# A change to a kernel

A Trainium2 kernel in raw Bass. Each change is traced through the code before it is run; then its result is given, and at the end why.

## The inputs

From the reference program:

~~~python
D_MODEL = 1024
BATCH = 1
SEQ = 512
DEPTH = 2
DEC_BATCH = 8
DEC_SEQ = 8
PAST_LEN = 1024
PAGE_SIZE = 128
N_A_LAYERS = DEPTH // 2
N_B_LAYERS = DEPTH - N_A_LAYERS
D_RNN = D_MODEL
N_LRU_BLOCKS = 8
LRU_BLOCK = D_RNN // N_LRU_BLOCKS
CONV_WIDTH = 4
LRU_C = 8.0
N_HEADS = 8
HEAD_DIM = D_MODEL // (2 * N_HEADS)
V_DIM = 2 * HEAD_DIM
D_FF = 2816
ROPE_THETA = 10000.0
Q_BLOCK = 128
NORM_EPS = 1e-6
N_ADA = 9
kernel_name = "yoco_hawk_diff_attn_macaron_adaln"
~~~

The reference program's inputs, by name, type and shape:

~~~text
x_prompt: float32 [1, 512, 1024]
x_sample: float32 [8, 8, 1024]
c_prompt: float32 [1, 1024]
c_sample: float32 [8, 1024]
state_conv: float32 [1, 8, 3, 1024]
state_h: float32 [1, 8, 1024]
cache_k: float32 [80, 128, 8, 2, 64]
cache_v: float32 [80, 128, 8, 128]
page_table: int32 [8, 8]
ada_w: float32 [2, 1024, 9216]
ada_b: float32 [2, 9216]
norm_g: float32 [2, 3, 1024]
ffn_w_gu: float32 [2, 2, 1024, 5632]
ffn_w_d: float32 [2, 2, 2816, 1024]
a_w_in: float32 [1, 1024, 2048]
a_conv_w: float32 [1, 4, 1024]
a_conv_b: float32 [1, 1024]
a_w_rg: float32 [1, 8, 128, 128]
a_b_rg: float32 [1, 1024]
a_w_ig: float32 [1, 8, 128, 128]
a_b_ig: float32 [1, 1024]
a_lambda: float32 [1, 1024]
a_w_out: float32 [1, 1024, 1024]
kv_ada_w: float32 [1024, 2048]
kv_ada_b: float32 [2048]
kv_norm_g: float32 [1024]
w_kv: float32 [1024, 2048]
b_w_q: float32 [1, 1024, 1024]
b_lambda: float32 [1, 4, 64]
b_subln_g: float32 [1, 128]
b_w_o: float32 [1, 1024, 1024]
final_g: float32 [1024]
~~~

## The kernel

This version passes the check below. Parts that the changes do not touch are left out, as marked.

~~~python
from contextlib import ExitStack
import math
import numpy as np
import concourse.bass as bass
from concourse import mybir
F32 = mybir.dt.float32
F32R = mybir.dt.float32r
I32 = mybir.dt.int32
ALU = mybir.AluOpType
ACT = mybir.ActivationFunctionType
AXX = mybir.AxisListType.X
P = 128
D_MODEL = 1024
SEQ = 512
DEC_BATCH = 8
DEC_SEQ = 8
PAST_LEN = 1024
PAGE = 128
N_HEADS = 8
HEAD_DIM = 64
# ... lines 21 to 27 left out
KT = D_MODEL // P
FT = D_FF // P
S_TOK = DEC_BATCH * DEC_SEQ
T = SEQ + S_TOK
TH = T // 2
PB = SEQ - TH
NC_ = 1 + DEC_BATCH
# ... lines 35 to 39 left out
TCH = TC // 2
# ... lines 41 to 44 left out
GROUP = 4
# ... lines 46 to 53 left out
CONST = {}
# ... lines 55 to 72 left out
CREDITS = {"k_out0": 16, "k_out1": 16, "v_out0": 16, "v_out1": 16, "w_done": 2, "w_lo": 2, "s0_free": 2,
           "s1_free": 2,
           "res_tmp": 1, "h_lo": 2,
           "rg_conv": NCV, "rg_scan": 2 * NSC, "rg_gate": NGA, "gates_done": 2, "rope_done": 2, "v_turned": 1,
           "v_ready": 2, "p_ready": 1, "att_ready": 2, "tp_done": 1, "attT_ready": 1, "pv_done": 8, "o_evac": 1,
           "nmx_ready": 1, "kg_done": 2, "ss_full": 1, "sp_ready": 1, "c_ready": 1, "at_done": 1,
           "at_ready": 1, "pvs_done": 1, "os_picked": 1, "os_evac": 1}
def trunk(nc, consts, xT, page_table, ada_w, w_gu, w_d8, w_d6, w_in, w_gate, w_out, w_kv, w_q, w_o, k_cache, v_cache,
          yT, conv_out, h_out, kT_out, v_prompt, v_sample):
    plan = []
    count = {"u": 0, "norm": 0, "stat": 1, "h": 0, "res": 0, "rope": 0}
    def stage(kind, units=0, **more):
# ... lines 85 to 97 left out
        norm(sh=tile0 + 8 * chunk0, sc=tile0 + 8 * chunk0 + 8, g=CONST["norm_g"][0] + 8 * (3 * layer + 2 * which))
# ... lines 99 to 107 left out
        norm(sh=tile0, sc=tile0 + 8, g=g)
# ... lines 109 to 135 left out
    with ExitStack() as ctx:
# ... lines 137 to 146 left out
        mod_g = sb("mod_g", [P, KT, NC_])
        sg = [sb(f"sg{j}", [P, T]) for j in range(2)]
# ... lines 149 to 152 left out
        rstd = sb("rstd", [P, T])
# ... lines 154 to 169 left out
        sums = [small[:, 168:170], small[:, 170:172]]
# ... lines 171 to 214 left out
        R = region
        hh_hi, hh_lo, h_hi, h_lo = R["hh_hi"], R["hh_lo"], R["h_hi"], R["h_lo"]
# ... lines 217 to 233 left out
        ps = ctx.enter_context(nc.psum_tensor("ps", [P, 8, 512], F32))
# ... lines 235 to 239 left out
        def c(name, a=0, b=None):
            at, n = CONST[name]
            return cst[:, at + a:at + (n if b is None else b)]
# ... lines 243 to 247 left out
        ident, ones = c("ident"), c("ones")
        sems = {}
# ... lines 250 to 253 left out
        for name in ("cst_in", "x_in", "pt_in", "cond_ready", "setup_done", "setup_exp", "setup_step", "raw_full0",
                     "raw_full1", "w_hi", "out0_full", "ada_full", "pro_full", "ada_done", "ada_rows", "ada_evac",
                     "cst_late", "gate_ready", "c_zero", "os_rows", "rg_gelu", "ada_turned", "sq_full", "sq_sum",
                     "sq_last", "half_full", "res_half", "sums_full", "rstd_ready", "ln_ready", "mod_ready", "norm_t",
                     "norm_hi", "norm_lo", "norm_sv", "norm_sx", "norm_shi", "norm_s", "hh_free", "y_ready", "out_y",
                     "h_hi", "gw_full0", "gw_full1", "rope_swap", "rope_t2",
                     "kh_full0", "kh_full1", "vh_full0", "vh_full1", "sc_full", "masked",
                     "coef_ready", "att_part", "s_small", "k_full0", "k_full1", *[f"v_full{i}" for i in range(N_PAGES)],
                     "qbd_zero", "qbd_ready", "smasked", "smax", "snmx", "srs", "so_sq", "so_ln", "so_sum",
# ... lines 263 to 269 stand in the diff
            return n + CREDITS.get(name, 0)
        def credit(eng, *names):
            for name in names:
# ... lines 273 to 275 left out
        def _(sp):
# ... lines 277 to 279 left out
            def group_load(g):
                if g == 8:
                    sp.wait_ge(sems["rg_scan"], NSC * KT + CREDITS["rg_scan"])
                if g == 19:
                    sp.wait_ge(sems["ss_lo"], 1)
                    sp.wait_ge(sems["h_lo"], h_out_o + CREDITS["h_lo"])
                if g >= 2:
                    sp.wait_ge(sems["ada_done"], 1 if g == 2 else g)
                tile, full = (ada_pro, "pro_full") if g == 1 else (ada, "ada_full")
# ... lines 289 to 331 left out
                                sp.wait_ge(sems["w_done"], u0 + CREDITS["w_done"])
# ... lines 333 to 345 left out
                    sp.wait_ge(sems["w_done"], u0 + CREDITS["w_done"])
# ... lines 347 to 369 left out
                    sp.dma_start(conv_out, conv_sb[:, :, :, :]).then_inc(sems["state_out"], 16)
                    sp.dma_start(h_out, h_sb[:, :, :]).then_inc(sems["state_out"], 16)
# ... lines 372 to 374 left out
                            sp.wait_ge(sems["y_ready"], 8 * n + k + 4)
                            sp.dma_start(yT[k:k + 4, :, TH * n:TH * n + TH].rearrange("k p t -> p k t"),
                                         y[:, k:k + 4, TH * n:TH * n + TH]).then_inc(sems["out_y"], 16)
                    sp.wait_ge(sems["state_out"], 32)
                    sp.wait_ge(sems["out_y"], 64)
        @block.tensor
        def _(pe):
            credit(pe, "os_picked", "w_done", "gates_done", "v_turned", "tp_done", "pv_done", "kg_done",
                   "ss_full", "at_done", "pvs_done")
            def ada_burst(g):
                tile, full, use = (ada_pro, "pro_full", 1) if g == 1 else (ada, "ada_full", max(g, 1))
# ... lines 386 to 388 left out
                for k in range(KT):
                    for t in range(GROUP):
                        mm = pe.matmul(ps[32 * t:32 * t + 32, 4 + g % 2, 0:256], act_c[:, k, :], tile[:, t, k, :],
                                       start=(k == 0), stop=(k == KT - 1))
                mm.then_inc(sems["ada_done"], 1)
            def ada_turn(g):
                pe.wait_ge(sems["ada_rows"], g + 1)
                for t in range(2):
                    at = 256 + GROUP * NC_ * t
                    mm = pe.matmul(ps[:, 4 + g % 2, at:at + GROUP * NC_], ada_row[g % 2][:, P * t:P * t + P],
                                   c("fold"), start=True, stop=True)
                mm.then_inc(sems["ada_turned"], 1)
            def tile_products(j, half_tile, rhs_hi, rhs_lo, s, k_tiles, ready, first, done):
                for k in range(k_tiles):
                    if ready:
                        pe.wait_ge(sems[ready], first + k + 1 + CREDITS[ready])
                    whi = w_hi[j][:, k, P * half_tile:P * half_tile + P]
                    wlo = w_lo[j][:, k, P * half_tile:P * half_tile + P]
                    for n in range(2):
                        for r in (rhs_hi, rhs_lo):
                            pe.matmul(ps[:, 2 * s + n, 0:TH], whi, r[:, k, TH * n:TH * n + TH],
                                      start=(k == 0 and r is rhs_hi), stop=False)
                    for n in range(2):
                        mm = pe.matmul(ps[:, 2 * s + n, 0:TH], wlo, rhs_hi[:, k, TH * n:TH * n + TH],
                                       start=False, stop=(k == k_tiles - 1))
                mm.then_inc(sems[done], 1)
            def part(j, t, n, k, rhs_hi, rhs_lo, k_tiles, bank=None):
                cols = slice(TH * n, TH * n + TH)
                whi, wlo = w_hi[j][:, k, P * t:P * t + P], w_lo[j][:, k, P * t:P * t + P]
                out = ps[:, 2 * t + (n if bank is None else bank), 0:TH]
                pe.matmul(out, whi, rhs_hi[:, k, cols], start=(k == 0), stop=False)
                pe.matmul(out, whi, rhs_lo[:, k, cols], start=False, stop=False)
                return pe.matmul(out, wlo, rhs_hi[:, k, cols], start=False, stop=(k == k_tiles - 1))
            def first_unit(u, j, norm, sums):
                pe.wait_ge(sems["w_lo"], u + 1 + CREDITS["w_lo"])
# ... lines 424 to 429 stand in the diff
                        pe.wait_ge(sems["norm_s"], norm + 1)
                    for k in range(KT):
                        pe.wait_ge(sems["norm_lo"], 16 * norm + 8 * n + k + 1)
                        end = n == 1 and k == KT - 1
                        for t in range(2):
                            mm = part(j, t, n, k, hh_hi, hh_lo, KT)
                            if end:
                                mm.then_inc(sems["w_done" if t else "out0_full"], 1)
                ada_turn(BURSTS[u])
            def first_pair(u, norm, sums, between=None):
                if u in BURSTS:
                    ada_burst(BURSTS[u])
                pe.wait_ge(sems["w_lo"], u + 1 + CREDITS["w_lo"])
# ... lines 443 to 448 stand in the diff
                        if n == 0 and m == 1:
                            pe.wait_ge(sems["w_lo"], u + 2 + CREDITS["w_lo"])
                        if n == 1 and u in ups:
                            pe.wait_ge(sems["pair_prod"], 2 * ups[u] + m + 1)
                        elif n == 1 and u == u_kv:
                            pe.wait_ge(sems["pair_bank"], m + 1)
                            pe.wait_ge(sems["pair_v"], m + 1)
                        elif n == 1:
                            pe.wait_ge(sems["pair_bank"], 2 + 2 * m + 2)
                        if n == 1 and m == 0:
                            pe.wait_ge(sems["norm_s"], norm + 1)
                        for k in range(KT):
                            if m == 0:
                                pe.wait_ge(sems["norm_lo"], 16 * norm + 8 * n + k + 1)
                            for t in range(2):
                                mm = part(m, t, n, k, hh_hi, hh_lo, KT, bank=m)
                                if k == KT - 1 and n == 1:
                                    mm.then_inc(sems["w_done" if t else "out0_full"], 1)
# ... lines 467 to 470 left out
                        if n == 0:
                            mm.then_inc(sems["pair_full"], 1)
                    if n == 0 and u in BURSTS:
                        ada_turn(BURSTS[u])
# ... lines 475 to 489 stand in the diff
                pe.wait_ge(sems["s1_free"], u + CREDITS["s1_free"])
                for k in range(KT):
                    pe.wait_ge(sems["h_lo"], first + k + 1 + CREDITS["h_lo"])
                    for t in range(2):
                        for n in range(2):
                            mm = part(j, t, n, k, h_hi, h_lo, KT)
                        if k == KT - 1:
                            mm.then_inc(sems["w_done" if t else "out0_full"], 1)
            def products_by_half(j, first):
                for n in range(2):
                    if n == 1:
                        pe.wait_ge(sems["ss_lo"], 1)
                    for k in range(KT):
                        if n == 0:
                            pe.wait_ge(sems["h_lo"], first + k + 1 + CREDITS["h_lo"])
                        whi, wlo = w_hi[j][:, k, 0:P], w_lo[j][:, k, 0:P]
                        for w, r in ((whi, h_hi), (whi, h_lo), (wlo, h_hi)):
                            mm = pe.matmul(ps[:, n, 0:TH], w, r[:, k, TH * n:TH * n + TH],
                                           start=(k == 0 and w is whi and r is h_hi), stop=(k == KT - 1 and w is wlo))
                mm.then_inc(sems["out0_full"], 1)
            def unit(u, j, rhs_hi, rhs_lo, k_tiles, ready, first, between=None, by_half=False):
                pe.wait_ge(sems["w_lo"], u + 1 + CREDITS["w_lo"])
                if u - 2 in pairs:
                    for n in range(2):
                        pe.wait_ge(sems["s0_free"], u - 1 + n + CREDITS["s0_free"])
                        for k in range(k_tiles):
                            mm = part(j, 0, n, k, rhs_hi, rhs_lo, k_tiles)
                    mm.then_inc(sems["out0_full"], 1)
                elif by_half:
                    pe.wait_ge(sems["s0_free"], u + CREDITS["s0_free"])
                    products_by_half(j, first)
                else:
                    pe.wait_ge(sems["s0_free"], u + CREDITS["s0_free"])
                    tile_products(j, 0, rhs_hi, rhs_lo, 0, k_tiles, ready if j == 0 else None, first, "out0_full")
                if u in BURSTS:
                    ada_burst(BURSTS[u])
                if between:
                    between()
                pe.wait_ge(sems["s1_free"], u + CREDITS["s1_free"])
# ... lines 529 to 538 stand in the diff
                    .then_inc(sems["sums_full"], 1)
            def turn_v(u, m):
                pe.wait_ge(sems["s1_free"], u + 1 + CREDITS["s1_free"])
                pe.wait_ge(sems["v_ready"], m + CREDITS["v_ready"])
                raw_v = vraw[m % 2]
                for b in range(4):
                    pe.transpose(ps[:, 6, P * b:P * b + P], raw_v[:, P * b:P * b + P], ident)
# ... lines 546 to 553 stand in the diff
                ada_turn(g)
            for s in plan:
                u0, norm = s["u"], s["norm"] - 1
                sums = s["stat"] - 1
                if s["kind"] == "rglru":
                    def gates(n, j, i):
# ... lines 560 to 564 left out
                        for g in range(2):
                            for q in range(2):
                                mm = pe.matmul(ps[:, 4 + 2 * g + q, 0:TCH], gw[j][:, P * g:P * g + P],
                                               xc[j][:, TCH * q:TCH * q + TCH], start=True, stop=True)
                        mm.then_inc(sems["gates_done"], 1)
                    first_unit(u0, 0, norm, sums)
# ... lines 571 to 576 left out
                if s["kind"] in ("up", "kv", "q"):
                    after_kv = s["kind"] == "up" and s["rope"] == N_HEADS and s["row"] == 0
                    for m in range(s["units"]):
# ... lines 580 to 585 left out
                        elif s["kind"] == "kv" and m == KT - 1:
                            pe.wait_ge(sems["w_lo"], u + 1 + CREDITS["w_lo"])
                            pe.wait_ge(sems["s0_free"], u + CREDITS["s0_free"])
                            pe.wait_ge(sems["s1_free"], u + CREDITS["s1_free"])
                            for k in range(KT):
                                for t in range(2):
                                    for n in range(2):
                                        mm = part(j, t, n, k, hh_hi, hh_lo, KT)
                                    if k == KT - 1 and t == 0:
                                        mm.then_inc(sems["out0_full"], 1)
                                mm.then_inc(sems["w_done" if k == KT - 1 else "hh_free"], 1)
# ... lines 597 to 601 left out
                if s["kind"] == "down":
                    h_all = s["h"]
                    for m in range(s["units"]):
                        kt = s["k"]
                        if s["sums"] and m == s["units"] - 1:
                            unit_with_sums(u0 + m, m % 2, kt, s["stat"])
                        elif s["u"] == u_out and m == 0:
                            unit_by_k(u0, 0, h_all - kt)
# ... lines 610 to 615 stand in the diff
                        n = P * (i + 1)
                        pe.wait_ge(sems["p_ready"], t + CREDITS["p_ready"])
                        for m in range(2):
                            rows = slice(64 * m, 64 * m + 64)
                            mm = pe.matmul(ps[:, 4 + m, 0:n], oT[rows, t // 4, P * i:P * i + P], kh[j][rows, 0:n],
                                           start=True, stop=True)
                        mm.then_inc(sems["sc_full"], 1)
                    def turn(n, i, t, more):
# ... lines 624 to 627 left out
                        for b in range(i + 1):
                            mm = pe.transpose(ps[:, 6, P * b:P * b + P], att[:, P * b:P * b + P], ident)
                        mm.then_inc(sems["tp_done"], 1)
                    def weigh(h, i, j, t):
# ... lines 632 to 637 left out
                        for b in range(i + 1):
                            mm = pe.matmul(ps[:, 7, P * i:P * i + P], vh[j][:, b, :], attT[:, P * b:P * b + P],
                                           start=(b == 0), stop=(b == i))
                        mm.then_inc(sems["pv_done"], 1)
                    def page_scores(b, g):
# ... lines 643 to 645 left out
                        for h in STRIP_ORDER:
                            strip = slice(32 * (h // 2), 32 * (h // 2) + 32)
                            mm = pe.matmul(ps[strip, g, :].rearrange("p (n k) -> p n k", k=PAGE),
# ... lines 649 to 651 left out
                    def new_scores(b, t):
                        pe.wait_ge(sems["attT_ready"], t + CREDITS["attT_ready"])
                        for h in STRIP_ORDER:
                            strip = slice(32 * (h // 2), 32 * (h // 2) + 32)
                            mm = pe.matmul(ps[strip, 6, 0:S_TOK], qbd[:, P * h + strip.start:P * h + strip.stop],
# ... lines 657 to 666 left out
                    def page_outputs(b, g):
                        if g == 0:
                            pe.wait_ge(sems["at_ready"], b + 1 + CREDITS["at_ready"])
                        for p in range(4 * g, 4 * g + 4):
                            pe.wait_ge(sems[f"v_full{p}"], 16 * b + 16)
                            for q in range(4):
                                mm = pe.matmul(ps[32 * q:32 * q + 16, 2, 0:256],
# ... lines 674 to 719 left out
                    pe.wait_ge(sems["w_done"], u0 + CREDITS["w_done"])
# ... lines 721 to 734 left out
        def _(act):
# ... lines 736 to 738 left out
                act.wait_ge(sems["w_done"], u[1] - 1 + CREDITS["w_done"])
                act.activation(w_hi[j][:, :, :].rearrange("p k n -> p (k n)"), raw[j][:, :], ACT.Copy)\
                   .then_inc(sems["w_hi"], 1)
            def split_half(u, j, half):
                if half == 0:
                    act.wait_ge(sems[f"raw_full{j}"], 16 * (u // 2 + 1))
                    act.wait_ge(sems["w_done"], u - 1 + CREDITS["w_done"])
                part = slice(4 * half, 4 * half + 4)
                cols = slice(4 * 256 * half, 4 * 256 * half + 4 * 256)
# ... lines 748 to 763 left out
            def square(st, k):
                act.wait_ge(sems["sq_sum"], 8 * st + k)
                act.activation(sg[k % 2][:, :], x[:, k, :], ACT.Square).then_inc(sems["sq_full"], 1)
            def square_half(st, n):
# ... lines 768 to 773 stand in the diff
                act.activation(cols, ps[:, 6 + n, 0:TH], ACT.Ln, scale=1.0 / D_MODEL, bias=eps_x)\
                   .then_inc(sems["ln_ready"], 1)
                act.wait_ge(sems["ln_ready"], 2 * st + n + 1)
                act.activation(cols, cols, ACT.Exp, scale=-0.5).then_inc(sems["rstd_ready"], 1)
            def norm_hi(s, n, k):
                i = 8 * n + k
                cols = slice(TH * n, SEQ if n else TH)
# ... lines 781 to 789 stand in the diff
                        act.wait_ge(sems["w_done"], s["u"] + CREDITS["w_done"])
                    norm_hi(s, 0, k)
                    if k == (4 if s["u"] in pairs else 3) and sums:
                        statistics(sums, 1)
                    if s["u"] in pairs and not freed and k in (3, 5):
                        split_half(s["u"] + 1, 1, (k - 3) // 2)
            def pair_gate(u, m, n):
                if n == 0:
                    act.wait_ge(sems["pair_full"], 2 * pairs[u] + m + 1)
                else:
                    act.wait_ge(sems["out0_full"], u + m + 1)
                act.activation(sg[1 - n][:, TH * m:TH * m + TH], ps[:, m, 0:TH], ACT.Silu)\
                   .then_inc(sems["s0_free" if n else "pair_gate"], 1)
            def pair_hi(u, m, n):
                if n == 0:
                    act.wait_ge(sems["pair_prod"], 2 * ups[u] + m + 1)
                else:
                    act.wait_ge(sems["s1_free"], u + m + 1 + CREDITS["s1_free"])
                act.activation(h_hi[:, m, TH * n:TH * n + TH], sg[1 - n][:, TH * m:TH * m + TH], ACT.Copy)\
                   .then_inc(sems["h_hi" if n else "pair_hi"], 1)
            def pair_rope(u, m, n):
                kv = u == u_kv
                for t in range(1 if kv else 2):
# ... lines 813 to 816 left out
                        act.wait_ge(sems["w_done" if t else "out0_full"], count("w_done" if t else "out0_full", u + m + 1))
                        act.wait_ge(sems["pair_rope"], (m if kv else 2 + 2 * m + t) + 1)
                    to, part = (swapped, m) if kv else ((q_swapped, q_a)[m], t)
# ... lines 820 to 825 left out
                        act.wait_ge(sems["w_done"], u + m + 1 + CREDITS["w_done"])
                    act.activation(vraw[m][:, TH * n:TH * n + TH], ps[:, 2 + m, 0:TH], ACT.Copy)\
                       .then_inc(sems["s1_free" if n else "pair_v"], 1)
# ... lines 829 to 842 left out
            act.wait_ge(sems["sq_sum"], 1)
# ... lines 844 to 853 left out
            for at, s in enumerate(plan):
                u0, h0 = s["u"], s["h"]
# ... lines 856 to 862 stand in the diff
                        if u0 in BURSTS:
                            ada_rows(BURSTS[u0])
# ... lines 865 to 868 left out
                    if after_kv:
                        act.wait_ge(sems["v_ready"], KT + CREDITS["v_ready"])
                        store_v(KT - 1)
                if s["kind"] == "up":
# ... lines 873 to 884 left out
                        act.wait_ge(sems["h_lo"], h0 + 2 + CREDITS["h_lo"])
                    for i in range(1 if u0 in pairs else 0, s["units"] // 2):
                        for j in range(2):
                            u, h = u0 + 2 * i + j, h0 + 2 * i + j
                            look_ahead(u0, i, j)
                            act.wait_ge(sems["out0_full"], u + 1)
                            act.wait_ge(sems["s1_free"], u - 1 + CREDITS["s1_free"])
                            act.activation(halves(sg[j][:, :]), slot(0), ACT.Silu).then_inc(sems["s0_free"], 1)
                            if u in BURSTS and u not in firsts:
                                ada_rows(BURSTS[u])
                            act.wait_ge(sems["s1_free"], u + 1 + CREDITS["s1_free"])
                            act.activation(h_hi[:, 2 * i + j, :], hf[j][:, :], ACT.Copy).then_inc(sems["h_hi"], 1)
                if s["kind"] == "down":
                    if "loaded" in s:
                        act.wait_ge(sems["v_used"], N_PAGES * DEC_BATCH)
                    def squares(u, k):
                        act.wait_ge(sems["s0_free"], u + 1 + CREDITS["s0_free"])
                        square(s["stat"], k)
                        if k < KT - 2:
                            act.wait_ge(sems["s1_free"], u + 1 + CREDITS["s1_free"])
                            square(s["stat"], k + 1)
                    for m in range(s["units"]):
                        u = u0 + m
                        if not (s["last"] and m == s["units"] - 1):
                            look_ahead(u0, m // 2, m % 2)
                        if u in BURSTS:
                            ada_rows(BURSTS[u])
# ... lines 912 to 922 stand in the diff
                            statistics(s["stat"], 1)
                if s["kind"] == "rglru":
                    def conv_in(n):
                        u = u0 + n
                        act.wait_ge(sems["out0_full"], u + 1)
# ... lines 928 to 930 left out
                        act.activation(seq_cols(xp, S0 + PADS, DEC_SEQ), by_seq(ps[:, 1, PB:TH]), ACT.Copy)\
                           .then_inc(sems["s0_free"], 1)
                    def square_y(n):
                        u = u0 + n
                        act.wait_ge(sems["w_done"], u + 1 + CREDITS["w_done"])
                        act.wait_ge(sems["s1_free"], u + CREDITS["s1_free"])
                        act.activation(halves(gv[:, 0:T]), slot(1), ACT.Square).then_inc(sems["rg_gelu"], 1)
# ... lines 938 to 962 left out
                        act.activation(h_hi[:, n, :], hf[j][:, :], ACT.Copy).then_inc(sems["h_hi"], 1)
# ... lines 964 to 1018 left out
                                act.wait_ge(sems["w_done"], u + 1 + CREDITS["w_done"])
                                act.wait_ge(sems["v_turned"], 2 * i + j - 1 + CREDITS["v_turned"])
                                act.activation(halves(vraw[j][:, :]), slot(1), ACT.Copy).then_inc(sems["s1_free"], 1)
# ... lines 1022 to 1070 left out
                        act.activation(h_hi[:, h, 0:SEQ], oT[:, h, 0:SEQ], ACT.Copy).then_inc(sems["h_hi"], 1)
# ... lines 1072 to 1102 left out
        def _(dve):
# ... lines 1104 to 1176 left out
            def split_unit(u, j):
                dve.wait_ge(sems["w_hi"], u + 1)
                dve.wait_ge(sems["w_done"], u - 1 + CREDITS["w_done"])
# ... lines 1180 to 1182 left out
            def ada_bias(g):
# ... lines 1184 to 1186 left out
                dve.tensor_tensor(mods[:, 8 * g:8 * g + 8, :].rearrange("p (q t) n -> p q t n", t=2), turned,
                                  bias.unsqueeze(3).to_broadcast([P, GROUP, 2, NC_]),
                                  ALU.add).then_inc(sems["ada_evac"], 1)
# ... lines 1190 to 1196 stand in the diff
                dve.wait_ge(sems["ada_evac"], s["sc"] // 8 + 1)
                dve.scalar_tensor_tensor(
                    mod_a[:, :, :], mods[:, s["sc"]:s["sc"] + 8, :], 1.0,
                    cst[:, s["g"]:s["g"] + 8].unsqueeze(2).to_broadcast([P, 8, NC_]), ALU.add, ALU.mult)\
                    .then_inc(sems["mod_ready"], 1)
                dve.wait_ge(sems["mod_ready"], s["norm"] + 1)
            def norm_gain(s, n, k):
                i = 8 * n + k
                cols = slice(TH * n, SEQ if n else TH)
                dve.scalar_tensor_tensor(ring[i % 4][:, 0:cols.stop - cols.start], x[:, k, cols], mod_a[:, k, 0:1],
                                         rstd[:, cols], ALU.mult, ALU.mult).then_inc(sems["norm_t"], 1)
            def norm_low(s, n, k):
                i = 8 * n + k
                cols = slice(TH * n, SEQ if n else TH)
                dve.wait_ge(sems["norm_hi"], 16 * s["norm"] + i + 1)
                dve.scalar_tensor_tensor(hh_lo[:, k, cols], ring[i % 4][:, 0:cols.stop - cols.start],
                                         mods[:, s["sh"] + k, 0:1], hh_hi[:, k, cols].bitcast(F32), ALU.add,
# ... lines 1214 to 1219 stand in the diff
                dve.wait_ge(sems["rstd_ready"], 2 * s["stat"] - 1)
                for k in range(2):
                    norm_gain(s, 0, k)
                for k in range(2, KT):
                    if k >= 4:
                        dve.wait_ge(sems["norm_lo"], 16 * s["norm"] + k - 3)
                    norm_gain(s, 0, k)
                    norm_low(s, 0, k - 2)
                for k in range(KT - 2, KT):
                    norm_low(s, 0, k)
            def pair_prod(u, m, n):
                if n == 0:
                    dve.wait_ge(sems["pair_gate"], 2 * ups[u] + m + 1)
                else:
                    dve.wait_ge(sems["w_done"], u + m + 1 + CREDITS["w_done"])
                    dve.wait_ge(sems["s0_free"], u + m + 1 + CREDITS["s0_free"])
                both = sg[1 - n][:, TH * m:TH * m + TH]
                dve.tensor_tensor(both, both, ps[:, 2 + m, 0:TH], ALU.mult)\
                   .then_inc(sems["s1_free" if n else "pair_prod"], 1)
            def pair_bank(u, m, n):
                kv = u == u_kv
                for t in range(1 if kv else 2):
# ... lines 1242 to 1245 left out
                    cols = slice(TH * n, TH * n + TH)
# ... lines 1247 to 1250 left out
            def pair_turn(u, m, n):
                kv = u == u_kv
                for t in range(1 if kv else 2):
                    half = m if kv else 2 + 2 * m + t
                    whole = m if kv else N_HEADS + 2 * m + t
                    cols = slice(TH * n, TH * n + TH)
                    out = rk[m][:, cols] if kv else oT[:, 2 * m + t, cols]
                    swap, part = (swapped, m) if kv else ((q_swapped, q_a)[m], t)
# ... lines 1259 to 1272 left out
                        dve.wait_ge(sems["s1_free" if t else "s0_free"], count("s1_free" if t else "s0_free", u + m + 1))
# ... lines 1274 to 1280 left out
            def norm_second(s):
                norm, sh = s["norm"], s["sh"]
                by_k = s_mod.rearrange("p (k c) -> p k c", k=KT)
                by_kb = s_mod.rearrange("p (k b c) -> p k b c", k=KT, b=DEC_BATCH)
                dve.wait_ge(sems["rstd_ready"], 2 * s["stat"])
# ... lines 1286 to 1291 left out
                dve.tensor_tensor(by_kb, by_kb, mods[:, sh:sh + 8, 1:NC_].unsqueeze(3).to_broadcast(
                    [P, KT, DEC_BATCH, DEC_SEQ]), ALU.add).then_inc(sems["norm_sx"], 1)
                norm_gain(s, 1, 0)
                norm_gain(s, 1, 1)
                dve.wait_ge(sems["norm_sx"], norm + 1)
                dve.wait_ge(sems["norm_shi"], norm + 1)
                dve.tensor_tensor(hh_lo[:, :, SEQ:T], by_k, hh_hi[:, :, SEQ:T].bitcast(F32), ALU.subtract)\
                   .then_inc(sems["norm_s"], 1)
                norm_low(s, 1, 0)
                for k in range(2, KT):
                    norm_gain(s, 1, k)
                    norm_low(s, 1, k - 1)
                    if k == 3 and s["u"] in pairs:
                        pair_out(s["u"], 0, 0)
                norm_low(s, 1, KT - 1)
            clear_sums()
            for k in range(KT - 1):
                add_square(0, k)
            for g in range(2):
# ... lines 1311 to 1326 stand in the diff
                dve.tensor_tensor(by_seq(r_tmp), by_seq(ps[:, 2 * t + 1, PB:TH]),
                                  mod_g[:, k, 1:NC_].unsqueeze(2).to_broadcast([P, DEC_BATCH, DEC_SEQ]),
                                  ALU.mult).then_inc(sems["res_tmp"], 1)
# ... lines 1330 to 1335 stand in the diff
                dve.scalar_tensor_tensor(halves(a[:, :]), slot(t), scale, halves(c("cos")), ALU.mult, ALU.mult)\
                   .then_inc(sems["s1_free" if t else "s0_free"], 1)
                dve.scalar_tensor_tensor(b[:, :], swap[:, :], scale, c("sin"), ALU.mult, ALU.mult)\
                   .then_inc(sems["rope_t2"], 1)
                dve.wait_ge(sems["rope_t2"], r + 1)
                dve.tensor_tensor(out, a[:, :], b[:, :], ALU.add).then_inc(sems["rope_done"], 1)
# ... lines 1342 to 1346 left out
                dve.tensor_copy(vts[j][:, :], ps[0:S_TOK, 7, 0:P]).then_inc(sems["v_ready"], 1)
            gates_set = 0
# ... lines 1349 to 1356 stand in the diff
                    if u0 in pairs:
                        if u0 in BURSTS:
# ... lines 1359 to 1370 stand in the diff
                        split_unit(u0 + 2, 0)
                        pair_prod(u0, 1, 1)
                    for i in range(1 if u0 in pairs else 0, s["units"] // 2):
                        for j in range(2):
                            u, h = u0 + 2 * i + j, h0 + 2 * i + j
                            split_unit(u + 1, 1 - j)
                            dve.wait_ge(sems["w_done"], u + 1 + CREDITS["w_done"])
                            dve.wait_ge(sems["s0_free"], u + 1 + CREDITS["s0_free"])
                            dve.wait_ge(sems["h_lo"], h - 1 + CREDITS["h_lo"])
                            dve.tensor_tensor(halves(hf[j][:, :]), halves(sg[j][:, :]), slot(1), ALU.mult)\
                               .then_inc(sems["s1_free"], 1)
                            if u in BURSTS:
                                ada_bias(BURSTS[u])
                if s["kind"] == "down":
                    if "loaded" in s:
                        dve.wait_ge(sems["v_used"], N_PAGES * DEC_BATCH)
                    if s["gate"]:
                        tile, half = s["gate"]
                        dve.wait_ge(sems["ada_evac"], tile // 8 + 1)
                        gates_set += 1
                        dve.tensor_scalar(mod_g[:, :, :], mods[:, tile:tile + 8, :], half, None, ALU.mult)\
                            .then_inc(sems["gate_ready"], 1)
                        dve.wait_ge(sems["gate_ready"], gates_set)
                    if s["sums"]:
                        clear_sums()
                    for m in range(s["units"]):
                        u = u0 + m
                        if not (s["last"] and m == s["units"] - 1):
# ... lines 1399 to 1409 stand in the diff
                    dve.wait_ge(sems["cst_late"], 16)
                    dve.memset(xp[:, 0:PADS], 0.0).then_inc(sems["rg_pad"], 1)
                    dve.wait_ge(sems["rg_pad"], 1)
                    def conv(n, j):
# ... lines 1414 to 1417 left out
                        dve.wait_ge(sems["s0_free"], u + 1 + CREDITS["s0_free"])
# ... lines 1419 to 1446 left out
                                                 ALU.mult).then_inc(sems["s1_free"], 1)
                        dve.wait_ge(sems["s1_free"], u + 1 + CREDITS["s1_free"])
# ... lines 1449 to 1475 left out
                        dve.wait_ge(sems["h_lo"], h0 + n - 1 + CREDITS["h_lo"])
# ... lines 1477 to 1639 left out
                    pool.wait_ge(sems["h_hi"], count("h_hi", h + m + 1))
# ... lines 1641 to 1644 left out
                    low.then_inc(sems["h_lo"], 1)
# ... lines 1646 to 1675 left out
                        pool.wait_ge(sems["h_hi"], h0 + h + 1)
                        pool.tensor_tensor(h_lo[:, h, 0:SEQ], oT[:, h, 0:SEQ], h_hi[:, h, 0:SEQ].bitcast(F32),
                                           ALU.subtract).then_inc(sems["h_lo"], 1)
# ... lines 1679 to 1681 left out
    half = HEAD_DIM // 2
# ... lines 1683 to 1767 left out
~~~

## The check

Each version is built for the chip and then run in the instruction-level simulator with its race detector on. The run must end, and the outputs must be finite and agree with the reference within bounds. A version can fail by a data race, a semaphore race, a deadlock, NaN or inf, wrong values, a read of memory that it has not written, or a refusal by the build. The simulator fills memory that was never written with NaN and refuses most reads of bytes that still belong to an earlier tile.

## Change 1, to the kernel above

~~~diff
--- before.py
+++ after.py
@@ -263,7 +263,7 @@
                      "so_rs", "so_n", "ss_sq", "ss_sum", "ss_ln", "ss_rs", "ss_n", "ss_hi", "ss_lo", "v_used",
                      "pair_full", "pair_gate", "pair_prod", "pair_hi", "pair_swap", "pair_bank", "pair_t2",
                      "pair_rope", "pair_v",
-                     "state_out",
+                     "state_out", "sq6_full", "sq6_sum",
                      "rg_pad", *CREDITS):
             sem(name)
         def count(name, n):
@@ -424,6 +424,7 @@
                 pe.wait_ge(sems["s0_free"], u + CREDITS["s0_free"])
                 pe.wait_ge(sems["s1_free"], u + CREDITS["s1_free"])
                 ada_burst(BURSTS[u])
+                acc_sums(sums, 1)
                 last_sums(sums, 1)
                 for n in range(2):
                     if n == 1:
@@ -443,6 +444,7 @@
                 pe.wait_ge(sems["s0_free"], u + CREDITS["s0_free"])
                 pe.wait_ge(sems["s1_free"], u + CREDITS["s1_free"])
                 if sums:
+                    acc_sums(sums, 1)
                     last_sums(sums, 1)
                 for n in range(2):
                     for m in range(2):
@@ -475,15 +477,16 @@
             def unit_with_sums(u, j, kt, st):
                 pe.wait_ge(sems["w_lo"], u + 1 + CREDITS["w_lo"])
                 pe.wait_ge(sems["s0_free"], u + CREDITS["s0_free"])
-                tile_products(j, 0, h_hi, h_lo, 0, kt, None, 0, "out0_full")
-                pe.wait_ge(sems["s1_free"], u + CREDITS["s1_free"])
                 for n in range(2):
-                    for k in range(kt):
-                        mm = part(j, 1, n, k, h_hi, h_lo, kt)
-                        if n == 1 and k == kt - 2:
-                            acc_sums(st)
-                    mm.then_inc(sems["w_done" if n else "half_full"], 1)
-                last_sums(st, 0)
+                    for t in range(2):
+                        if (n, t) == (0, 1):
+                            pe.wait_ge(sems["s1_free"], u + CREDITS["s1_free"])
+                        for k in range(kt):
+                            mm = part(j, t, n, k, h_hi, h_lo, kt)
+                            if (n, t, k) == (1, 0, kt - 2):
+                                acc_sums(st, 0)
+                                last_sums(st, 0)
+                        mm.then_inc(sems[("out0_full", "w_done")[t] if n else "half_full"], 1)
             def unit_by_k(u, j, first):
                 pe.wait_ge(sems["w_lo"], u + 1 + CREDITS["w_lo"])
                 pe.wait_ge(sems["s0_free"], u + CREDITS["s0_free"])
@@ -529,10 +532,12 @@
                 tile_products(j, 1, rhs_hi, rhs_lo, 1, k_tiles, None, 0, "w_done")
                 if u in BURSTS:
                     ada_turn(BURSTS[u])
-            def acc_sums(st):
-                pe.wait_ge(sems["sq_sum"], 8 * st + 8)
-                for n in range(2):
-                    pe.matmul(ps[:, 6 + n, 0:TH], ones, rstd[:, TH * n:TH * n + TH], start=True, stop=False)
+            def acc_sums(st, n):
+                if st and n == 0:
+                    pe.wait_ge(sems["sq6_sum"], st)
+                else:
+                    pe.wait_ge(sems["sq_sum"], 8 * st + 8)
+                pe.matmul(ps[:, 6 + n, 0:TH], ones, rstd[:, TH * n:TH * n + TH], start=True, stop=False)
             def last_sums(st, n):
                 pe.wait_ge(sems["sq_last"], 2 * st + n + 1)
                 pe.matmul(ps[:, 6 + n, 0:TH], ones, sg[1][:, TH * n:TH * n + TH], start=False, stop=True)\
@@ -546,8 +551,8 @@
                 pe.transpose(ps[0:S_TOK, 7, 0:P], raw_v[:, SEQ:T], ident).then_inc(sems["v_turned"], 1)
             pe.wait_ge(sems["cst_in"], 16)
             pe.wait_ge(sems["cond_ready"], 1)
-            acc_sums(0)
             for n in range(2):
+                acc_sums(0, n)
                 last_sums(0, n)
             for g in range(2):
                 ada_burst(g)
@@ -610,6 +615,7 @@
                         else:
                             unit(u0 + m, m % 2, h_hi, h_lo, kt, "h_lo", h_all - kt, by_half=("loaded" in s and m == 0))
                     if s["last"]:
+                        acc_sums(s["stat"], 1)
                         last_sums(s["stat"], 1)
                 if s["kind"] == "attention":
                     def scores(i, j, t):
@@ -768,6 +774,10 @@
                 act.wait_ge(sems["sq_sum"], 8 * st + KT - 1)
                 cols = slice(TH * n, TH * n + TH)
                 act.activation(sg[1][:, cols], x[:, KT - 1, cols], ACT.Square).then_inc(sems["sq_last"], 1)
+            def square_six(st, n):
+                act.wait_ge(sems["sq_sum"], 8 * st + KT - 1)
+                cols = slice(TH * n, TH * n + TH)
+                act.activation(sg[0][:, cols], x[:, KT - 2, cols], ACT.Square).then_inc(sems["sq6_full"], 1)
             def statistics(st, n):
                 act.wait_ge(sems["sums_full"], 2 * st + n + 1)
                 cols = rstd[:, TH * n:TH * n + TH]
@@ -781,9 +791,9 @@
                 act.wait_ge(sems["norm_t"], 16 * s["norm"] + i + 1)
                 act.activation(hh_hi[:, k, cols], ring[i % 4][:, 0:cols.stop - cols.start], ACT.Identity,
                                bias=mods[:, s["sh"] + k, 0:1]).then_inc(sems["norm_hi"], 1)
-            def norm_first(s, sums, freed):
+            def norm_first(s, sums, freed, blocks=range(KT)):
                 act.wait_ge(sems["ada_evac"], s["sh"] // 8 + 1)
-                for k in range(KT):
+                for k in blocks:
                     if freed and k < KT - 1:
                         act.wait_ge(sems["hh_free"], k + 1)
                     elif freed:
@@ -856,7 +866,7 @@
                 if s["kind"] == "norm":
                     after_kv = at and plan[at - 1]["kind"] == "kv"
                     if not after_kv:
-                        norm_first(s, s["stat"] - 1, False)
+                        norm_first(s, s["stat"] - 1, False, range(2, KT) if at else range(KT))
                     elif u0 in pairs:
                         split_unit((u0 // 2, u0 + 1), 1)
                     if u0 in pairs:
@@ -912,11 +922,18 @@
                         if s["sums"]:
                             if m == s["units"] - 1:
                                 act.preload_act_table_set("natural_log_exp_and_others")
-                            squares(u, 2 * m)
+                            else:
+                                squares(u, 2 * m)
                     if s["sums"]:
-                        act.wait_ge(sems["res_half"], s["stat"])
+                        act.wait_ge(sems["res_half"], 2 * s["stat"] - 1)
+                        square_six(s["stat"], 0)
+                        act.wait_ge(sems["res_half"], 2 * s["stat"])
                         square_half(s["stat"], 0)
                         statistics(s["stat"], 0)
+                        act.wait_ge(sems["s0_free"], u0 + s["units"] + CREDITS["s0_free"])
+                        square_six(s["stat"], 1)
+                        if not s["last"]:
+                            norm_first(plan[at + 1], 0, False, range(2))
                         act.wait_ge(sems["s1_free"], u0 + s["units"] + CREDITS["s1_free"])
                         square_half(s["stat"], 1)
                         if s["last"]:
@@ -1190,7 +1207,7 @@
             def clear_sums():
                 dve.memset(rstd[:, :], 0.0).then_inc(sems["sq_sum"], 1)
             def add_square(st, k):
-                dve.wait_ge(sems["sq_full"], 7 * st + k + 1)
+                dve.wait_ge(sems["sq_full"], (7 + 6 * (st - 1) if st else 0) + k + 1)
                 dve.wait_ge(sems["sq_sum"], 8 * st + k + 1)
                 dve.tensor_tensor(rstd[:, :], rstd[:, :], sg[k % 2][:, :], ALU.add).then_inc(sems["sq_sum"], 1)
             def modulation(s):
@@ -1214,6 +1231,23 @@
                                          ALU.subtract).then_inc(sems["norm_lo"], 1)
             def after_kv(s):
                 return s["norm"] and plan[plan.index(s) - 1]["kind"] == "kv"
+            def norm_start(s):
+                dve.wait_ge(sems["h_lo"], s["h"] + CREDITS["h_lo"])
+                dve.wait_ge(sems["rstd_ready"], 2 * s["stat"] - 1)
+                for k in range(2):
+                    norm_gain(s, 0, k)
+                for k in range(2):
+                    norm_low(s, 0, k)
+            def norm_rest(s):
+                dve.wait_ge(sems["s1_free"], s["u"] + CREDITS["s1_free"])
+                for k in range(2, 4):
+                    norm_gain(s, 0, k)
+                for k in range(4, KT):
+                    dve.wait_ge(sems["norm_lo"], 16 * s["norm"] + k - 3)
+                    norm_gain(s, 0, k)
+                    norm_low(s, 0, k - 2)
+                for k in range(KT - 2, KT):
+                    norm_low(s, 0, k)
             def norm_first(s):
                 dve.wait_ge(sems["h_lo"], s["h"] + CREDITS["h_lo"])
                 dve.wait_ge(sems["s1_free"], s["u"] - (1 if after_kv(s) else 0) + CREDITS["s1_free"])
@@ -1311,16 +1345,12 @@
                 ada_bias(g)
             modulation(plan[0])
             split_unit(0, 0)
-            def residual(u, k, t, res, half=None):
-                if half:
-                    dve.wait_ge(sems["half_full"], half)
-                    dve.scalar_tensor_tensor(x[:, k, 0:TH], ps[:, 2 * t, 0:TH], mod_g[:, k, 0:1], x[:, k, 0:TH],
-                                             ALU.mult, ALU.add).then_inc(sems["res_half"], 1)
-                    dve.wait_ge(sems["w_done"], u + 1 + CREDITS["w_done"])
-                else:
-                    dve.wait_ge(sems["w_done" if t else "out0_full"], count("w_done" if t else "out0_full", u + 1))
-                    dve.scalar_tensor_tensor(x[:, k, 0:TH], ps[:, 2 * t, 0:TH], mod_g[:, k, 0:1], x[:, k, 0:TH],
-                                             ALU.mult, ALU.add)
+            def residual_first(u, k, t, full, n):
+                dve.wait_ge(sems[full], n)
+                return dve.scalar_tensor_tensor(x[:, k, 0:TH], ps[:, 2 * t, 0:TH], mod_g[:, k, 0:1], x[:, k, 0:TH],
+                                                ALU.mult, ALU.add)
+            def residual_second(u, k, t, res):
+                dve.wait_ge(sems["w_done" if t else "out0_full"], count("w_done" if t else "out0_full", u + 1))
                 dve.scalar_tensor_tensor(x[:, k, TH:SEQ], ps[:, 2 * t + 1, 0:PB], mod_g[:, k, 0:1], x[:, k, TH:SEQ],
                                          ALU.mult, ALU.add)
                 dve.wait_ge(sems["s0_free" if t else "s1_free"], count("s0_free" if t else "s1_free", u + t))
@@ -1330,6 +1360,35 @@
                 dve.wait_ge(sems["res_tmp"], res + 1 + CREDITS["res_tmp"])
                 dve.tensor_tensor(x[:, k, SEQ:T], r_tmp, x[:, k, SEQ:T], ALU.add)\
                    .then_inc(sems["s1_free" if t else "s0_free"], 1)
+            def residual(u, k, t, res):
+                full = "w_done" if t else "out0_full"
+                residual_first(u, k, t, full, count(full, u + 1))
+                residual_second(u, k, t, res)
+            def add_six(st, n):
+                cols = slice(TH * n, TH * n + TH)
+                dve.wait_ge(sems["sq6_full"], 2 * st + n - 1)
+                dve.wait_ge(sems["sq_sum"], 8 * st + KT - 1)
+                dve.tensor_tensor(rstd[:, cols], rstd[:, cols], sg[0][:, cols], ALU.add)\
+                   .then_inc(sems["sq_sum" if n else "sq6_sum"], 1)
+            def last_unit(s, u, norm):
+                st, res = s["stat"], s["res"]
+                for t in range(2):
+                    residual_first(u, KT - 2 + t, t, "half_full", 2 * st - 1 + t).then_inc(sems["res_half"], 1)
+                    if t == 0:
+                        add_six(st, 0)
+                residual_second(u, KT - 2, 0, res + KT - 2)
+                add_six(st, 1)
+                if norm:
+                    norm_start(norm)
+                else:
+                    final_rows(s, 0, range(2))
+                residual_second(u, KT - 1, 1, res + KT - 1)
+            def final_rows(s, n, blocks):
+                cols = slice(TH * n, TH * n + TH)
+                dve.wait_ge(sems["rstd_ready"], 2 * s["stat"] + 1 + n)
+                for k in blocks:
+                    dve.scalar_tensor_tensor(y[:, k, cols], x[:, k, cols], c("final_g")[:, k:k + 1],
+                                             rstd[:, cols], ALU.mult, ALU.mult).then_inc(sems["y_ready"], 1)
             def rope(u, t, r, scale, out, swap, a, b):
                 dve.wait_ge(sems["w_done" if t else "out0_full"], count("w_done" if t else "out0_full", u + 1))
                 dve.wait_ge(sems["rope_swap"], r + 1)
@@ -1349,8 +1408,10 @@
             for at, s in enumerate(plan):
                 u0, h0 = s["u"], s["h"]
                 if s["kind"] == "norm":
-                    if not after_kv(s):
+                    if at == 0:
                         norm_first(s)
+                    elif not after_kv(s):
+                        norm_rest(s)
                     if u0 in pairs:
                         split_unit(u0 + 1, 1)
                     norm_second(s)
@@ -1359,12 +1420,8 @@
                             ada_bias(BURSTS[u0])
                         pair_out(u0, 1, 0)
                 if s["kind"] == "final":
-                    for n in range(2):
-                        cols = slice(TH * n, TH * n + TH)
-                        dve.wait_ge(sems["rstd_ready"], 2 * s["stat"] - 1 + n)
-                        for k in range(KT):
-                            dve.scalar_tensor_tensor(y[:, k, cols], x[:, k, cols], c("final_g")[:, k:k + 1],
-                                                     rstd[:, cols], ALU.mult, ALU.mult).then_inc(sems["y_ready"], 1)
+                    final_rows(plan[at - 1], 0, range(2, KT))
+                    final_rows(plan[at - 1], 1, range(KT))
                 if s["kind"] == "up":
                     if u0 in pairs:
                         pair_prod(u0, 0, 1)
@@ -1399,11 +1456,14 @@
                             split_unit(u + 1, 1 - m % 2)
                         if s["sums"] and not s["last"] and m == s["units"] - 1:
                             modulation(plan[at + 1])
-                        for t in range(2):
-                            k = 2 * m + t
-                            residual(u, k, t, s["res"] + k, s["stat"] if s["sums"] and k == KT - 1 else None)
-                            if s["sums"] and k < KT - 1:
-                                add_square(s["stat"], k)
+                        if s["sums"] and m == s["units"] - 1:
+                            last_unit(s, u, None if s["last"] else plan[at + 1])
+                        else:
+                            for t in range(2):
+                                k = 2 * m + t
+                                residual(u, k, t, s["res"] + k)
+                                if s["sums"]:
+                                    add_square(s["stat"], k)
                         if u in BURSTS:
                             ada_bias(BURSTS[u])
                 if s["kind"] == "rglru":
~~~

### Trace

1. The hunks in order.
- Names: `sq6_full`, `sq6_sum` added.
- PE `first_unit`, `first_pair`, last down: `acc_sums(.., 1)` put before `last_sums(.., 1)`, bank 7.
- PE `unit_with_sums`: order becomes (n,t) = (0,0),(0,1),(1,0),(1,1), banks 0,2,1,3; both sums matmuls of half 0 (bank 6) sit inside (1,0); `half_full` now +2.
- `acc_sums` takes one half; the start-up loop follows.
- ACT: `square_six` into `sg[0]` by halves; `norm_first` takes `blocks`; the down tail is reordered.
- DVE: `add_square` count, `norm_start`/`norm_rest`, `residual` split, `add_six`, `last_unit`, `final_rows`, and the callers.

2. New semaphores. Both names enter the list that feeds `sem(name)`. `sq6_full` is raised by ACT only, `sq6_sum` by DVE only. Neither name has two engines raising it.

3. Do the `sq_sum` counts still meet the waits? Statistic 0: `clear_sums` plus 7 adds = 8. Statistic 1: clear gives 9, adds k=0..5 give 15, `add_six(1,1)` gives 16 = 8·1+8, which `acc_sums(1,1)` awaits. `add_six` and `square_six` wait for 8·1+7 = 15, so the k=5 add has ended. The next clear gives 17. Consistent.

4. `sq_full`: statistic 0 uses 7 squares. Later, `squares` runs for m=0..2 with k=0,2,4, each emitting k and k+1 since k<6, so 6. The wait is (7+6(st-1))+k+1: st=1, k=0 gives 8; st=1, k=5 gives 13; st=2, k=0 gives 14. Matches.

5. Half counts. For st=1 PE raises `half_full` to 1 after (0,0) and 2 after (0,1). DVE waits 2·1-1+t, so 1 then 2. `res_half` goes 1, 2, and ACT waits 1 then 2. For st=2: 3, 4. `out0_full` and `w_done` still rise once each, at (1,0) and (1,1). The last in-group increment sits on the last matmul; the Trainium skill's tensor engine page states that matmuls complete in program order.

6. Is there a cycle around the PE stop at (1,0,kt-2)? PE waits `sq6_sum` >= 1, then `sq_last` >= 3. DVE: `residual_first(6)` needs `half_full` 1, already raised; `add_six(1,0)` needs ACT's `square_six(1,0)`, which needs `res_half` 1. Then `residual_first(7)` needs `half_full` 2, also raised; `res_half` 2 lets `square_half(1,0)` raise `sq_last` to 3. None needs a product after the stop. PE goes on. DVE `residual_second(6)` then waits `out0_full`, which PE now reaches. No cycle there.

7. Tail. ACT `statistics(1,0)` waits `sums_full` 3, raised by the matmul inside (1,0). ACT then waits `s0_free` u0+units+2, which `residual_second(6)` raises, and runs `square_six(1,1)`. DVE `add_six(1,1)` waits `sq6_full` 2. DVE `norm_start` waits `rstd_ready` 2·stat-1; the norm's stat is st+1 = 2 (the caller's `s["stat"] - 1`), so 3 = 2·1+0+1. DVE gains 0,1 raise `norm_t`; ACT `norm_first(.., range(2))` makes `norm_hi` 1,2; DVE lows follow; then `residual_second(7)` raises `s1_free`, which ACT awaits only afterwards. ACT's own `ada_evac` wait for `sh` is weaker than the one in `modulation`, already passed by DVE. Every wait has a producer ahead of it.

8. Could bank 6 or 7 collide? The last unit uses banks 0 to 3. ACT reads bank 6 after `sums_full`. Bank 7's group now opens in the next first unit, directly before the matmul that closes it; bursts use banks 4 and 5. DVE reads bank 0 while PE writes 2, then bank 2 while PE writes 1: the PSUM page's rule goes by bank and quadrant, and these banks differ. Each product group's start is its own k=0 in its own bank, so the interleaved sums clear no bits of it.

9. `rstd` halves. `acc_sums(1,0)` reads columns 0:TH after `sq6_sum`; ACT overwrites them with Ln only after `sums_full`; `add_six(1,1)` and `acc_sums(1,1)` touch the other half. `norm_gain(0..1)` reads the first half after `rstd_ready`. Closed.

10. `sg`. `square_six` overwrites `sg[0]`, last read by the k=4 add, covered by `sq_sum` 15. `sg[1]`, last read by the k=5 add, is covered by the same wait. Each half of `sg[0]` is written once and read after its own `sq6_full` value.

11. `norm_rest`: gains 2,3 go to ring 2,3. k=4 needs `norm_lo` 16·norm+1, already given by `norm_start`; low 2, then k=5 low 3; k=6 waits for 3 and k=7 for 4, both issued by then; lows 6,7 end it. Each low occurs once, in order 0..7, so the PE's `norm_lo` waits keep their meaning. ACT's second call covers 2..7, including k=3 or 4 with `statistics(sums, 1)` and the pair splits. With `at` 0 the whole old path runs on both engines.

12. Removed waits. The old `norm_first` waited `s1_free` before touching the ring and `hh`; `norm_start` keeps only `h_lo`. Blocks 0 and 1 of `x` were finished by earlier units, so `x` needs no more. The down products read `h_hi`, `h_lo`, not `hh`, and `h` is made from `hh`, so `h_lo` at its full count implies the old readers of `hh` have ended. What the ring shares storage with is left out; the after-kv path, which subtracts one from the same wait, already fills it while a unit's slot 1 is outstanding. `norm_rest` restores the wait before block 7 is read.

13. Final rows. `final_rows` waits 2·st+1+n, equal to the old 2·(st+1)-1+n. `y_ready` rises in the order k=0..7 of half 0, then half 1, as the stores at 8n+k+4 need. Half 0's statistic used to follow every product on PE; now (1,1) can still be reading `h_hi`, `h_lo` while `y[:, 0:2, 0:TH]` is written. Does `y` overlay `h`? Its allocation is left out, so no printed line shows an overlap; some risk remains.

14. `residual_second` keeps the `s0_free`/`s1_free` and `res_tmp` waits. `last_unit` passes res+6 and res+7, so `res_tmp` advances as before; with t=1 it waits `s0_free` at u+1, raised by the k=6 call before it. `w_done` is waited before bank 3 is read.

15. Weighing: no count disagrees, and no cycle appears. The riskiest accesses are the early `ring`/`hh` writes, closed by the `h_lo` wait as far as printed, and the early `y` rows, whose storage is unseen. A race there is the leading alternative; a pass is forecast.

Verdict before the run: it passes the check (chance of passing: 75 in 100).

### Result

The version passed the check. It also gave the right result on a Trainium2 chip.

## Why change 1 passed

A near version deadlocked:

~~~text
DeadlockException: Deadlock detected!
simulate(): machine quiescent with 52 timeline(s) still parked — deadlock:
  core 0 I-207: parked on SemWait { wait: SyncWait { sync_type: semaphore, id: 202, ant_name: Some("s_w_lo"), wait_mode: sem_ge_imm, wait_value: Some(47), wait_reg: None }, receive_overhead_ns: 0 }
  core 0 I-21287: parked on SemWait { wait: SyncWait { sync_type: semaphore, id: 204, ant_name: Some("s_s1_free"), wait_mode: sem_ge_imm, wait_value: Some(45), wait_reg: None }, receive_overhead_ns: 4 }
[cut]
~~~

From that version to this one:

~~~diff
--- before.py
+++ after.py
@@ -1208,5 +1208,5 @@
                 dve.memset(rstd[:, :], 0.0).then_inc(sems["sq_sum"], 1)
             def add_square(st, k):
-                dve.wait_ge(sems["sq_full"], 7 * st + k + 1)
+                dve.wait_ge(sems["sq_full"], (7 + 6 * (st - 1) if st else 0) + k + 1)
                 dve.wait_ge(sems["sq_sum"], 8 * st + k + 1)
                 dve.tensor_tensor(rstd[:, :], rstd[:, :], sg[k % 2][:, :], ALU.add).then_inc(sems["sq_sum"], 1)
~~~

Raising and awaiting `sq_full` could most easily have gone wrong. ACT now gives block 6 of a down stage with sums to `square_six`, and block 7 stays with `square_half`, so `squares` raises `sq_full` only for k=0..5: six per statistic after the first, which gives seven. The line that keeps it right is `(7 + 6 * (st - 1) if st else 0) + k + 1`. For st=1 it asks for 8 to 13, and for st=2 it starts at 14.

The near version differs only there, with `7 * st + k + 1`. At st=1 both agree. At st=2, k=0 it asks for 15, while 7+6+1 gives 14. The 15th needs ACT to square k=1, but `squares` first waits `s1_free` at u+1 plus credits, and DVE raises that in the residual of k=1, after the stuck `add_square`. That is a cycle of ACT and DVE.

The message shows a timeline parked on `s1_free` at 45. With 2 credits this fits u=42 in `squares`, or u=43 at the PE, and is likely this cycle; the message does not name the pair, and the `w_lo` 47 park is likely downstream. The rule comes from the code: a cumulative wait must count the increments really issued.

The new order of the first half's sums is closed by the `half_full`, `res_half`, `sq6_full` and `sq6_sum` counts.

The trace in hindsight. The forecast was right, and step 4 decided it: "7+6(st-1)", with 14 at st=2, k=0, is the line whose absence deadlocked the near version. Step 7 is false in "makes `norm_hi` 1,2": `norm_low` waits `16 * s["norm"] + i + 1`, so the values there are 16·norm+1 and 16·norm+2, that is 17 and 18 for norm 1. Step 12 is false in "`norm_start` keeps only `h_lo`": it also waits `rstd_ready` at `2 * s["stat"] - 1`. Neither changes the result. Steps 12 and 13 rested on left-out allocations of the ring and `y`; the race detector's pass settles those doubts for the simulator, and the chip run gave right values.

To carry over. When a change moves some blocks of a loop to other semaphores, recount the increments per round of the old semaphore at the second later round too, since the first round after the start can still agree with the old formula.
